# A change to a kernel

A Trainium2 kernel in Tile. Each change is traced through the code before it is run; then its result is given, and at the end why.

## The inputs

From the reference program:

~~~python
D_MODEL = 1024
BATCH = 1
SEQ = 512
DEPTH = 1
PLE_DIM = 256
EPS = 1e-6
GM_WIDTH = 512
GM_GROUPS = 8
GM_CHUNK = 128
HG_HEADS = 4
HG_KEY = 128
HG_VAL = 128
HG_CHUNK = 64
HG_KW = HG_HEADS * HG_KEY
HG_VW = HG_HEADS * HG_VAL
IN_SPLITS = [GM_WIDTH, GM_WIDTH, HG_KW, HG_KW, HG_VW, HG_VW, D_MODEL, D_MODEL]
IN_COLS = sum(IN_SPLITS)
N_GROUPS = 4
EXP_PER_GROUP = 8
N_EXPERTS = N_GROUPS * EXP_PER_GROUP
TOP_K = 2
D_EXPERT = 512
MOE_BLOCK = 128
CHUNK = 64
Q_BLOCK = 128
SB_HEADS = 8
SB_HEAD_DIM = 64
SB_WIDTH = SB_HEADS * SB_HEAD_DIM
GLA_HEADS = 4
GLA_KEY_WIDTH = D_MODEL // 2
GLA_VALUE_WIDTH = D_MODEL
GLA_DK = GLA_KEY_WIDTH // GLA_HEADS
GLA_DV = GLA_VALUE_WIDTH // GLA_HEADS
GLA_GATE_RANK = 16
GLA_GATE_TAU = 16.0
D_FF = 4 * D_MODEL
SPLIT_SIZES = (SB_WIDTH, SB_WIDTH, SB_WIDTH,
               GLA_KEY_WIDTH, GLA_KEY_WIDTH, GLA_VALUE_WIDTH, GLA_VALUE_WIDTH, GLA_GATE_RANK,
               D_MODEL, D_MODEL)
_drawn_inputs = setup_inputs
def setup_inputs(seed=0):
    out = dict(first_inputs(seed))
    for name, value in second_inputs(seed + 1).items():
        if name != "x":
            out[name + "_2"] = value
    return out
def setup_inputs(seed=0):
    import zlib
    import numpy as np
    out = dict(_drawn_inputs(seed))
    spreads = {}
    factors = {'gm_ln_g': 8.0,
     'gm_ln_b': 27.722,
     'hg_lb_param': 4.399,
     'g_ple': 5.382,
     'norm_mix_2': 3.531,
     'b_gate_up_2': 3.983,
     'gla_norm_2': 21.502,
     'norm_mlp_2': 10.646,
     'norm_final_2': 8.046}
    for name, (base, spread) in spreads.items():
        noise = np.random.default_rng([zlib.crc32(name.encode()), seed]).standard_normal(out[name].shape)
        drawn = base * np.exp(spread * noise) if base else spread * noise
        out[name] = __import__('jax').numpy.asarray(drawn.astype(out[name].dtype))
    for name, factor in factors.items():
        out[name] = (out[name] * factor).astype(out[name].dtype)
    return out
~~~

## The kernel

This version passes the check below. Parts that the changes do not touch are left out, as marked.

~~~python
from contextlib import ExitStack, contextmanager
from itertools import chain, cycle
import concourse.bass as bass
import concourse.tile as tile
from concourse import mybir
F32 = mybir.dt.float32
F32R = mybir.dt.float32r
BF = mybir.dt.bfloat16
I32 = mybir.dt.int32
U8 = mybir.dt.uint8
U32 = mybir.dt.uint32
AF = mybir.ActivationFunctionType
OP = mybir.AluOpType
AX = mybir.AxisListType
PSUM = bass.MemoryType.PSUM
P = 128
T = 512
NT = T // P
D = 1024
KD = D // P
EPS = 1e-6
RD = 32.0
RING = 8
TMP = 5
LA = 0
LB = 1
PLE_AT = 9
AHEAD = 9
HI0 = 2048
NEG = -3.0e38
def f32v(ap):
    return ap.bitcast(F32)
def f32r(ap):
    return ap.bitcast(F32R)
class Net:
    def __init__(self, ctx, tc):
        self.ctx, self.tc, self.nc = ctx, tc, tc.nc
        self.cst = ctx.enter_context(tc.tile_pool(name="cst", bufs=1))
        self.ps, self.kind = None, {}
        self.tanh = None
        self.parts = 1
        self.ring = ctx.enter_context(tc.tile_pool(name="ring", bufs=RING))
        self.wk = ctx.enter_context(tc.tile_pool(name="wk", bufs=2))
    def pool(self, name, bufs=1, side="left"):
        return self.tc.tile_pool(name=name, bufs=bufs, side=side, reuse_waits="tile")
    @contextmanager
    def banks(self, **kind):
        self.kind = kind or {"acc": 4, "tr": 2, "m": 2}
        self.trm = cycle(("tr", "m"))
        self.accs = cycle(("acc", "h") if "h" in kind else ("acc",))
        with self.tc.tile_pool(name="ps", bufs=1, space=PSUM, reuse_waits="tile") as self.ps:
            yield
    def bank(self, kind, name, n=1):
        return self.ps.tile([P, 512] if n == 1 else [P, n, 512], F32, tag=kind, bufs=self.kind[kind], name=name)
    def acc(self, name="acc"):
        return self.bank(next(self.accs), name)
    def trp(self, name="trp"):
        return self.bank("tr", name)
    def either(self, name):
        return self.bank(next(self.trm), name)
    def misc(self, name="misc"):
        return self.bank("m", name)
    def tmp(self, name, shape=(P, 512), dt=F32, tag="t", bufs=TMP):
        return self.wk.tile(list(shape), dt, tag=tag, bufs=bufs, name=name)
    def constants(self, a):
        nc, cst = self.nc, self.cst
        X = cst.tile([P, NT, D], F32, name="X")
        self.X = X
        pool = self.ctx.enter_context(self.pool("hs"))
        self.hs = [(pool, "h%d" % i, 1) for i in range(4)]
        self.new_hT()
        n = KD + 4 * KD + 12
        graw = cst.tile([n, P], F32, name="graw")
        nc.sync.dma_start(graw[:KD], a["g_mix"][0].rearrange("(k p) -> k p", p=P))
        self.w0 = [self.ring.tile([P, 4, 512], F32, tag="w", name="wraw") for _ in range(2)]
# ... lines 76 to 79 left out
        self.ss = cst.tile([P, NT, 4], F32, name="ss")
        rows, col = [], {"g_mix": 0}
        n = KD
        for name, src in (("g_ffn", a["g_ffn"][0]), ("g_ple", a["g_ple"][0]),
# ... lines 84 to 86 left out
            k = src.shape[0] // P
            rows.append((n, k, src))
            col[name] = n
            n += k
        for r, k, src in rows:
            nc.sync.dma_start(graw[r:r + k, :], src.rearrange("(k p) -> k p", p=P))
        io = cst.tile([P, P], F32, name="io")
# ... lines 94 to 96 left out
        ident = cst.tile([P, P], F32, name="ident")
        nc.vector.tensor_scalar(ident, io, 0.0, None, op0=OP.is_equal)
        self.ident = ident
        self.graw, self.gc, self.col = graw, cst.tile([P, n], F32, name="gc"), col
        self.r1 = cst.tile([P, NT], F32, name="r1")
        self.mhalf = cst.tile([P, 16], F32, name="mhalf")
        nc.vector.memset(self.mhalf, -0.5)
    def new_hT(self):
        tiles = [slot_tile(s, F32R) for s in self.hs]
        self.hT = [Blocks(tiles, i) for i in range(2)]
    def gains(self, i):
        nc = self.nc
        n = KD if i == 0 else self.graw.shape[0]
        p = self.trp("gp")
        nc.tensor.transpose(p[:, :n], self.graw[:n], self.ident[:n, :n])
        if i:
            nc.vector.tensor_copy(self.gc[:, KD:], p[:, KD:n])
        c0, c1 = ((0, KD), (KD, self.col["lb0"]))[i]
        nc.vector.tensor_scalar(self.gc[:, c0:c1], p[:, c0:c1], RD, None, op0=OP.mult)
    def g(self, name, k):
        c = self.col[name] + k
        return self.gc[:, c:c + 1]
    def bcast_row(self, pool, name, src, n):
        t = pool.tile([P, n], F32, name=name)
        self.nc.sync.dma_start(t, bass.AP(tensor=src.tensor, offset=src.offset, ap=[[0, P], [1, n]]))
        return t
    def rpow(self, out, ms):
        n = ms.shape[1]
        self.nc.gpsimd.tensor_tensor(out, ms, self.mhalf[:, :n], op=OP.pow)
    def split(self, hi, lo, src, scale=1.0, dve=False, pool=None):
        nc = self.nc
        if dve:
            nc.vector.tensor_copy(hi, src)
        else:
            nc.scalar.activation(hi, src, AF.Copy, scale=scale)
        if isinstance(scale, float) and scale == 1.0:
            (pool or nc.vector).tensor_tensor(lo, src, f32v(hi), op=OP.subtract)
        else:
            nc.vector.scalar_tensor_tensor(lo, src, scale, f32v(hi), op0=OP.mult, op1=OP.subtract)
    def split3(self, parts, src, dve=False):
        nc, r = self.nc, self.tmp("r3", src.shape) if src.shape[1] == 512 else self.tmp("r3s", src.shape, tag="r3s", bufs=2)
        if dve:
            nc.vector.tensor_copy(parts[0], src)
        else:
            nc.scalar.activation(parts[0], src, AF.Copy)
        nc.vector.tensor_tensor(r, src, parts[0], op=OP.subtract)
        if dve and src.shape[1] < 512:
            nc.vector.tensor_copy(parts[1], r)
        else:
            nc.scalar.activation(parts[1], r, AF.Copy)
        (nc.gpsimd if dve and src.shape[1] == 512 else nc.vector).tensor_tensor(parts[2], r, parts[1], op=OP.subtract)
    def hilo(self, pool, name, k, n=T):
        return (pool.tile([P, k, n], F32R, name=name + "_h"), pool.tile([P, k, n], F32R, name=name + "_l"))
    def sumsq(self, t, n, x=None, col=0, eng=0):
        nc = self.nc
        x = self.X[:, t, n * 512:(n + 1) * 512] if x is None else x
        out = self.ss[:, t, col + n:col + n + 1]
        jk = self.wk.tile([P, 512], BF, tag="jk", bufs=1, name="jk")
        if eng == 0:
            nc.scalar.activation(jk, x, AF.Square, accum_out=out)
        else:
            nc.vector.scalar_tensor_tensor(jk, x, 1.0, x, op0=OP.mult, op1=OP.mult, accum_out=out)
    def rnorm(self, t):
        st = self.wk.tile([P, 2], F32, tag="st", bufs=8, name="st")
        self.nc.vector.scalar_tensor_tensor(st[:, 0:1], self.ss[:, t, 0:1], D * EPS, self.ss[:, t, 1:2], op0=OP.add,
                                            op1=OP.add)
        self.rpow(st[:, 1:2], st[:, 0:1])
        return st[:, 1:2]
    def step(self, gname, scale=None, dst=None, n=2):
        nc = self.nc
        hT = dst or self.hT
        xs = {}
        def go(t):
            r = (scale or self.rnorm)(t)
            for j in range(2):
                x = self.X[:, t, j * 512:(j + 1) * 512]
                if r is not None:
                    xn = self.tmp("xn")
                    if j:
                        go.ins[j] = nc.scalar.activation(xn, x, AF.Copy, scale=r).ins
                    else:
                        go.ins[j] = nc.vector.tensor_scalar(xn, x, r, None, op0=OP.mult).ins
                    x = xn
                xs[t, j] = x
            if t % n == n - 1:
                for j in range(2):
                    self.turn(gname, hT, [xs[u, j] for u in range(t - n + 1, t + 1)], t - n + 1, j)
        go.ins = [None, None]
        return go
    def turn(self, gname, hT, xs, t, j):
        n = len(xs)
        s = slice(t * P, (t + n) * P)
        m = 4 // n
        for k in range(0, 4, m):
            p = self.trp()
            for i in range(m):
                for u in range(n):
                    self.nc.tensor.transpose(p[:, (i * n + u) * P:(i * n + u + 1) * P],
                                             xs[u][:, (k + i) * P:(k + i + 1) * P], self.ident)
            for i in range(m):
                kk = 4 * j + k + i
                self.split(hT[0][:, kk, s], hT[1][:, kk, s], p[:, i * n * P:(i + 1) * n * P], self.g(gname, kk))
    def wraw(self, src, k, n):
        raw = self.ring.tile([P, k, n], F32, tag="w", name="wraw")
        self.nc.sync.dma_start(raw, src.rearrange("(k p) n -> p k n", p=P))
        return raw
    def wtile(self, src, k, n):
        return self.wsplit(self.wraw(src, k, n), k, n)
    def wsplit(self, raw, k, n, dst=None, pool=()):
        h, l = dst or [self.ring.tile([P, k, n], F32R, tag="w", name=x) for x in ("whi", "wlo")]
        for i in range(0, k, k // self.parts):
            s = slice(i, i + k // self.parts)
            self.split(h[:, s], l[:, s], raw[:, s], pool=self.nc.gpsimd if i in pool else None)
        return h, l
    def mm3(self, out, lh, ll, rh, rl, start, stop, **kw):
        mm = self.nc.tensor.matmul
        mm(out, lhsT=lh, rhs=rh, start=start, stop=False, **kw)
        mm(out, lhsT=lh, rhs=rl, start=False, stop=False, **kw)
        mm(out, lhsT=ll, rhs=rh, start=False, stop=stop, **kw)
    def fm_acc(self, out, w, m, x, nk, start=True, stop=True, k0=0):
        s = slice(m * P, (m + 1) * P)
        for k in range(nk):
            self.mm3(out, w[0][:, k, s], w[1][:, k, s], x[0][:, k0 + k, :], x[1][:, k0 + k, :],
                     start and k == 0, stop and k == nk - 1)
    def tm_acc(self, out, x, t, ws, start=True, stop=True, k0=0):
        s = slice(t * P, (t + 1) * P)
        kk = [(w, k) for w in ws for k in range(w[0].shape[1])]
        for i, (w, k) in enumerate(kk):
            self.mm3(out, x[0][:, k0 + i, s], x[1][:, k0 + i, s], w[0][:, k, :], w[1][:, k, :],
                     start and i == 0, stop and i == len(kk) - 1)
    def exp_ln(self):
        with ExitStack() as order:
            if self.tanh:
                order.enter_context(self.tc.issue_after(self.tanh))
            return self.nc.scalar.preload_act_table_set("natural_log_exp_and_others").ins
    def th1(self, src, name="th"):
        e = self.tmp(name)
        self.tanh = self.nc.scalar.activation(e, src, AF.Tanh, scale=0.5).ins
        return e
# ... lines 236 to 274 left out
def mixer1(N, a, mg):
    nc = N.nc
    w_in = a["w_in"][0]
    with ExitStack() as ctx:
# ... lines 279 to 287 left out
        slots = [(pool, "m%d" % t, 1) for t in range(NT)]
        mT = TileBlocks([slot_tile(s, F32R, (2, KD, P)) for s in slots])
        for c in range(4):
# ... lines 291 to 298 left out
            raw = N.ring.tile([P, 8, 256], F32, tag="w", name="wraw")
# ... lines 300 to 315 left out
def out_proj(N, w, mT, loaded=None, done=None, pool=None):
    nc = N.nc
    for n in range(2):
        def add(t, p):
            xs = N.X[:, t, n * 512:(n + 1) * 512]
            nc.vector.tensor_tensor(xs, p, xs, op=OP.add)
            N.sumsq(t, n)
        if n:
            N.proj_tm(w, n * 512, mT, add, loaded, done=done, pool=pool)
        else:
            N.proj_tm(w, n * 512, mT, add)
def gmlp(N, a, w_in, hT, ya):
    nc = N.nc
    with N.pool("gm") as gm:
        lng = N.bcast_row(gm, "lng", a["gm_ln_g"][0], 512)
        lnb = N.bcast_row(gm, "lnb", a["gm_ln_b"][0], 512)
        bsp = gm.tile([P, 4, P], F32, name="bsp")
# ... lines 333 to 336 left out
        wsp = gm.tile([P, 8, P], F32, name="wsp")
        nc.sync.dma_start(wsp, a["gm_w_sp"][0].rearrange("g t s -> t g s"))
        wspT = gm.tile([P, 8, P], F32, name="wspT")
# ... lines 340 to 346 left out
        v = gm.tile([P, NT, 512], F32, name="v")
        u = gm.tile([P, 4, 512], F32, name="u")
        def ev(t, p):
            nc.scalar.activation(v[:, t, :], p, AF.Gelu_apprx_tanh)
            st = N.wk.tile([P, 12], F32, tag="bn", bufs=4, name="bn")
            nc.vector.bn_stats(st[:, 0:6], v[:, t, :])
            nc.vector.bn_aggr(st[:, 6:8], st[:, 0:6])
            nc.vector.tensor_scalar(st[:, 8:9], st[:, 7:8], EPS, None, op0=OP.add)
            N.rpow(st[:, 9:10], st[:, 8:9])
            nc.vector.tensor_scalar(v[:, t, :], v[:, t, :], st[:, 6:7], st[:, 9:10], op0=OP.subtract, op1=OP.mult)
            nc.vector.tensor_tensor(v[:, t, :], v[:, t, :], lng, op=OP.mult)
            nc.vector.tensor_tensor(v[:, t, :], v[:, t, :], lnb, op=OP.add)
        N.proj_tm(w_in, 512, hT, ev)
        def eu(m, p):
            nc.scalar.activation(u[:, m, :], p, AF.Gelu_apprx_tanh)
# ... lines 362 to 374 left out
def hgrn(N, a, w_in, hT, yb):
    nc = N.nc
    C = 64
    with N.pool("hg") as hg:
        rst = hg.tile([P, T], F32, name="rst")
        nc.vector.memset(rst, 1.0)
        nc.vector.memset(rst[:, 0::C], 0.0)
        ci = hg.tile([P, 64], F32, name="ci")
# ... lines 383 to 385 left out
        cm = hg.tile([P, 64], U8, name="cm")
        cmi = nc.vector.tensor_scalar(cm, ci, 0.0, None, op0=OP.is_ge)
        att = []
        for i in range(2):
            z = hg.tile([P, 4, 64], F32, name=f"att{i}")
            nc.vector.memset(z, 0.0)
            att.append(z)
        vv = hg.tile([P, NT, 512], F32, name="hv")
        G = hg.tile([P, NT, 512], F32, name="hG")
        hgn = N.bcast_row(hg, "hgn", a["hg_norm_g"][0], 512)
        ps = [N.acc() for _ in range(NT)]
        w0 = [[N.ring.tile([P, 4, 512], F32R, tag="w", name=x) for x in ("whi", "wlo")] for _ in range(2)]
# ... lines 398 to 417 left out
        lb = hg.tile([P, 32], F32, name="lb")
# ... lines 419 to 428 left out
        def eg(t, p):
            s = N.th1(p, "og")
            nc.vector.scalar_tensor_tensor(G[:, t, :], s, 1.0, hgn, op0=OP.add, op1=OP.mult)
        wf, wq = {}, {}
        for hp in range(2):
# ... lines 434 to 436 left out
            for m in range(2):
                h = 2 * hp + m
                p = N.acc("pf")
                N.fm_acc(p, wf, m, hT, KD)
                k, s = N.tmp("hk"), N.tmp("hf")
# ... lines 442 to 453 left out
                eb = hg.tile([P, T], F32, tag="heb", bufs=2, name="heb")
# ... lines 455 to 457 left out
                ki = hg.tile([P, T], F32, tag="hki", bufs=2, name="hki")
# ... lines 459 to 468 left out
                ke = hg.tile([P, T], F32, tag="hke", bufs=2, name="hke")
                nc.scalar.activation(ke, pt, AF.Copy)
                eb_.append(eb); ki_.append(ki); ke_.append(ke)
            wq = N.wtile(w_in[:, 1024 + hp * 256:1024 + (hp + 1) * 256], KD, 256)
            for m in range(2):
                p = N.acc("pq")
                N.fm_acc(p, wq, m, hT, KD)
                s = N.th1(p, "hq")
                nc.vector.scalar_tensor_tensor(s, s, 1.0, p, op0=OP.add, op1=OP.mult)
                qd = hg.tile([P, T], F32, tag="hqd", bufs=2, name="hqd")
                nc.vector.scalar_tensor_tensor(qd, s, 0.5, eb_[m], op0=OP.mult, op1=OP.mult)
                qd_.append(qd)
            S_ = []
            for m in range(2):
# ... lines 483 to 491 left out
                S = hg.tile([P, 7, P], F32, tag="hS", bufs=2, name="hS")
                S_.append(S)
                pd = [N.misc("pds0"), N.misc("pds1")]
                for c in range(7):
# ... lines 496 to 510 left out
            for m in range(2):
# ... lines 512 to 525 left out
                st = hg.tile([P, 12], F32, tag="hst", bufs=4, name="hst")
                jk = hg.tile([P, P], F32, tag="jk2", bufs=2, name="jk2")
# ... lines 528 to 531 left out
                y = hg.tile([P, NT, P], F32, tag="hy", bufs=2, name="hy")
# ... lines 533 to 539 left out
CAP = 64
NONE = 4096
NE = 32
class Weights:
    def __init__(self, N, a, slots, runs):
        self.N, self.free, self.i, self.got = N, list(slots), 0, {}
        w1, w3, w2 = a["w1"][0], a["w3"][0], a["w2"][0]
        self.src = []
        def up(w, e):
            self.src += [w[e + i, h * 512:(h + 1) * 512, :].rearrange("(p k) n -> p k n", p=P)
                         for h in range(2) for i in range(2)]
        for e0, e1 in runs:
            up(w1, e0)
            for e in range(e0, e1, 2):
                up(w3, e)
                if e + 2 < e1:
                    up(w1, e + 2)
                if e == NE - 2:
                    self.src += [w2[e + i, :, n * 512:(n + 1) * 512].rearrange("(k p) n -> p k n", p=P)
                                 for n in range(2) for i in range(2)]
                else:
                    self.src += [w2[e + i, h * 256:(h + 1) * 256, :].rearrange("(p k) (c n) -> p (k c) n", p=P, c=2)
                                 for h in range(2) for i in range(2)]
    def fetch(self, n, i=None):
        for i in range(self.i if i is None else i, (self.i if i is None else i) + n):
            slot = self.free.pop(0)
            raw = slot_tile(slot, F32)
            self.N.nc.sync.dma_start(raw, self.src[i])
            self.got[i] = raw, slot
    def next(self):
        i, self.i = self.i, self.i + 1
        if i not in self.got:
            self.fetch(1, i)
        raw, slot = self.got.pop(i)
        self.free.append(slot)
        return raw
    def drop(self, slots):
        for s in slots:
            self.free.remove(s)
def moe(N, a, mg, mixed):
    nc, tc = N.nc, N.tc
    X = N.X
    with ExitStack() as ctx:
        ctx.enter_context(N.banks(acc=2, h=2, tr=2, m=2))
        mo = ctx.enter_context(N.pool("mo"))
        c = {"mo": mo}
        def small(name, shape, dt=F32):
            c[name] = mo.tile(list(shape), dt, name=name)
            return c[name]
        wr = small("wr", [P, KD, 36])
        nc.sync.dma_start(wr[:, :, 0:NE], a["w_exp"][0].rearrange("(k p) n -> p k n", p=P))
        nc.sync.dma_start(wr[:, :, NE:], a["w_grp"][0].rearrange("(k p) n -> p k n", p=P))
        gp = small("gp", [P, 2, 4])
        nc.sync.dma_start(gp, a["g_ffn"][0].rearrange("(h p k) -> p h k", h=2, k=4))
        nc.gpsimd.tensor_scalar(gp, gp, RD, None, op0=OP.mult)
        c["gp"] = gp.rearrange("p h k -> p (h k)")
        small("lg", [P, NT, 40])
        small("m8", [P, NT, 8])
        small("x8", [P, NT, 8])
        small("Mb", [P, NT, NE], BF)
        small("q", [P, 2, NT])
        small("e12", [P, 2, NT])
# ... lines 602 to 610 left out
        c["xd"] = ctx.enter_context(tc.tile_pool(name="xd", bufs=1, space=bass.MemoryType.DRAM)).tile([T, D], F32, name="xd")
        slot = small("slot", [P, 2, NT])
        more = small("more", [P, 1], I32)
        base = small("base", [P, 1])
        nc.gpsimd.iota(small("p2", [P, NE // 2]), pattern=[[4 * CAP, NE // 2]], base=0, channel_multiplier=2,
                       allow_small_or_imprecise_dtypes=True)
        iot = small("iot", [P, P])
        nc.gpsimd.iota(iot, pattern=[[2, P]], base=0, channel_multiplier=0, allow_small_or_imprecise_dtypes=True)
        nc.gpsimd.memset(c["lg"], NEG)
        nc.gpsimd.memset(base, 0.0)
        i32 = small("i32", [P, NE])
        nc.gpsimd.iota(i32, pattern=[[1, NE]], base=0, channel_multiplier=0, allow_small_or_imprecise_dtypes=True)
        two = small("two", [P, P], BF)
        before = small("before", [P, P], BF)
        nc.gpsimd.memset(two, 2.0)
        nc.vector.tensor_scalar(before, N.io, 0.0, 2.0, op0=OP.is_gt, op1=OP.mult)
        for k in range(KD):
            nc.gpsimd.tensor_scalar(wr[:, k, :], wr[:, k, :], N.g("g_ffn", k), None, op0=OP.mult)
        we = ctx.enter_context(N.pool("we"))
        rg = ctx.enter_context(N.pool("rg"))
        rtags = [(rg, "r%d" % i, 1) for i in range(4)]
        tags = [(we, "e%d" % i, 1) for i in range(3)]
        ring = [(N.ring, "w", RING)] * RING
        first = rtags[1:2] + rtags[:1] + rtags[2:] + tags + N.hs[3:] + ring[4:]
        W = Weights(N, a, first, [(0, NE)])
        H = [slot_tile(s, BF, (NT, D)) for s in N.hs[:3]]
        O = small("O", [P, 2, NT, P], BF)
        router = Router(N, mo, H, wr, c)
        def loaded():
            W.fetch(len(first))
        d = Dispatch(N, [(None, O[:, 0])] * 2, c, 0, (), H)
        router.d = d
        mixed(loaded, router.tile)
        W.free = mg[:3] + ring[:4]
        W.fetch(7, len(first))
        xT = slot_tile(mg[3], F32, (2, KD, P))
        bufs = [(xT[:, i], O[:, i]) for i in range(2)]
# ... lines 648 to 650 left out
        def where():
            with N.pool("rt", side="right") as rt, N.tc.issue_after(d.last.ins):
                gating(N, rt, c)
            W.drop(rtags[1:2])
            c["SG"] = slot_tile(rtags[1], F32)
            spread(N, c["SG"], slot, 0)
            spread(N, c["SG"], c["gates"], 2)
        def embed():
            W.drop(tags[1:] + ring[:4])
            next(pl.steps)
        def rest():
            next(pl.steps, 0)
            W.free += ring[:4]
        steps = {PLE_AT + i: lambda: next(pl.steps, 0) for i in range(1, 4)}
        steps.update({-1: where, PLE_AT: embed, PLE_AT + 4: rest})
        xs, pa = experts(N, bufs, c, W, 0, 14, [d], then=steps, H=H)
        over = [s for s in W.free if s not in ring][-3:]
        W.drop(over)
        W.fetch(AHEAD)
        n = nc.values_load(more[:1, 0:1], min_val=0, max_val=7)
        def places():
            r, bad = N.tmp("sr", [P, 2, NT], tag="sr", bufs=1), N.tmp("sbad", [P, 2, NT], tag="sb", bufs=1)
            nc.vector.tensor_scalar(r, c["q"], base, None, op0=OP.subtract)
            nc.vector.scalar_tensor_tensor(slot, c["e12"], 2.0 * CAP, r, op0=OP.mult, op1=OP.add)
            nc.vector.tensor_scalar(bad, r, 0.0, None, op0=OP.is_lt)
            nc.vector.scalar_tensor_tensor(bad, r, 2.0 * CAP, bad, op0=OP.is_ge, op1=OP.add)
            nc.vector.tensor_tensor(slot, slot, bad, op=OP.add)
            spread(N, c["SG"], slot, 0)
        with tc.If(n > 0):
            with tc.For_i(0, n, 1):
                nc.vector.tensor_scalar(base, base, 2.0 * CAP, None, op0=OP.add)
                places()
                xT = slot_tile(over[2], F32, (KD, P))
                experts(N, [(xT, O[:, 0])], c, Weights(N, a, over[:2], [(e, e + 2) for e in range(0, NE, 2)]),
                        0, NE // 2)
            nc.vector.memset(base, 0.0)
            places()
        W.free += over
        experts(N, bufs, c, W, 14, 16, xs, pa, {15: lambda: pl.load(W, rtags), 16: pl.start})
        return pl.finish(tags[:1] + mg)
class Router:
    def __init__(self, N, mo, H, wr, c):
        self.N, self.mo, self.H, self.wr, self.c, self.pl = N, mo, H, wr, c, None
    def half(self, t, j):
        N, nc = self.N, self.N.nc
# ... lines 696 to 700 left out
        x = N.tmp("xr")
        if t == NT - 1 and j:
            nc.vector.tensor_copy(x, p)
        else:
# ... lines 705 to 708 left out
    def parts(self, t, j):
        h = slice(j * 512, (j + 1) * 512)
        self.N.split3([x[:, t, h] for x in self.H], self.N.X[:, t, h], t == NT - 1 and j == 1)
    def tile(self, t):
        N, nc, c = self.N, self.N.nc, self.c
# ... lines 714 to 723 left out
        def st(name, n, dt=F32):
            return self.mo.tile([P, n], dt, tag=name, bufs=2, name=name)
        i32, slot, e12, q = (c[x] for x in ("i32", "slot", "e12", "q"))
# ... lines 727 to 744 left out
            nc.tensor.matmul(pp, lhsT=c["two"], rhs=c["Mb"][:, s, :], start=s == 0, stop=False)
        nc.tensor.matmul(pp, lhsT=c["before"], rhs=Mb, start=t == 0, stop=True)
# ... lines 747 to 760 left out
def gating(N, rt, c):
    nc = N.nc
    m8, x8, lg, gates, q, more = (c[x] for x in ("m8", "x8", "lg", "gates", "q", "more"))
    def st(name, shape, dt=F32):
        return rt.tile([P] + list(shape), dt, name=name)
# ... lines 766 to 786 left out
def slot_tile(slot, dt, shape=(4, 512)):
    pool, tag, bufs = slot
    return pool.tile([P] + list(shape), dt, tag=tag, bufs=bufs, name="w" + tag)
class Blocks:
    def __init__(self, tiles, i):
        self.tiles, self.i = tiles, i
    def __getitem__(self, at):
        p, k, s = at
        return self.tiles[k // 2][p, k % 2 * 2 + self.i, s]
def TileBlocks(tiles):
    return [TileBlock(tiles, i) for i in range(2)]
class TileBlock:
    def __init__(self, tiles, i):
        self.tiles, self.i = tiles, i
    def __getitem__(self, at):
        p, k, s = at
        return self.tiles[s.start // P][p, self.i, k, s.start % P:(s.stop - 1) % P + 1]
def spread(N, out, x, i):
    for k in range(2):
        p = N.trp("sp")
        for t in range(NT):
            N.nc.tensor.matmul(p[:, t * P:(t + 1) * P], lhsT=x[:, k, t:t + 1].to_broadcast([P, P]), rhs=N.ident,
                               start=True, stop=True)
        N.nc.scalar.activation(out[:, i + k, :], p, AF.Copy)
def every(k, n=4):
    return slice(k // n * n * P + k % n, (k // n + 1) * n * P, n)
class Dispatch:
    def __init__(self, N, bufs, c, pi, ts=range(NT), H=None):
        self.N, self.H, self.c, self.n, self.ps = N, H, c, 0, None
        self.pi = pi
        self.xT, self.O = bufs[pi % len(bufs)]
        self.two = len(bufs)
        sg = c["slot"]
        if pi:
            sg = N.tmp("sg", [P, 2, NT], tag="sg", bufs=2)
            N.nc.vector.tensor_scalar(sg, c["slot"], 4.0 * CAP * pi, None, op0=OP.subtract)
        for t in ts:
            self.places(t, sg)
    def places(self, t, sg):
        nc, iot = self.N.nc, self.c["iot"]
        o1 = self.c["mo"].tile([P, P], BF, tag="o1", bufs=2, name="o1")
        nc.vector.tensor_scalar(o1, iot, sg[:, 0, t:t + 1], None, op0=OP.is_equal)
        self.last = nc.vector.scalar_tensor_tensor(self.O[:, t, :], iot, sg[:, 1, t:t + 1], o1, op0=OP.is_equal,
                                                   op1=OP.add)
    def add(self, p, k, t, start=False):
        for i in range(3):
            self.mm = self.N.nc.tensor.matmul(p, lhsT=self.H[i][:, t, every(k)], rhs=self.O[:, t, :],
                                              start=start and i == 0, stop=t == NT - 1 and i == 2, skip_group_check=True)
    def out(self, p, k):
        N, nc = self.N, self.N.nc
        if k % 2:
            nc.scalar.activation(self.xT[:, k, :], p, AF.Copy, scale=self.c["gp"][:, k:k + 1])
        else:
            self.last = nc.vector.tensor_scalar(self.xT[:, k, :], p, self.c["gp"][:, k:k + 1], None, op0=OP.mult)
    def fetch(self):
        self.norm()
        N, nc, c = self.N, self.N.nc, self.c
        idx = c["mo"].tile([P, 1], I32, tag="idx", bufs=2, name="idx")
        nc.vector.tensor_scalar(idx, self.r[:, 3:4], float(NONE), None, op0=OP.add)
        self.xg = c["xg"][:, self.pi % 2, :]
        nc.gpsimd.indirect_dma_start(out=self.xg, out_offset=None, in_=c["xd"][:, :],
                                     in_offset=bass.IndirectOffsetOnAxis(ap=idx[:, 0:1], axis=0),
                                     bounds_check=T - 1, oob_is_err=False)
        return self
    def go(self):
        p = self.N.either("pxT")
        for i in range(4):
            k = self.n + i
            if self.H:
                for t in range(NT):
                    self.add(p[:, i * P:(i + 1) * P], k, t, t == 0 and i == 0)
            else:
                self.mm = self.N.nc.tensor.transpose(p[:, i * P:(i + 1) * P], self.xg[:, every(k)], self.N.ident)
        for i in range(4):
            self.out(p[:, i * P:(i + 1) * P], self.n + i)
        self.n += 4
        if self.n == KD and self.H:
            self.norm()
        return self
    def norm(self):
        N, nc = self.N, self.N.nc
        p = N.either("pr")
        for t in range(NT):
            nc.tensor.matmul(p[:, :6], lhsT=self.O[:, t, :], rhs=self.c["r"][:, t, :], start=t == 0, stop=t == NT - 1)
        r = self.c["mo"].tile([P, 4], F32, tag="rsl%d" % self.two, bufs=4, name="rsl")
        nc.vector.tensor_reduce(r[:, 2:4], p[:, :6].rearrange("p (a b) -> p a b", b=3), axis=AX.X, op=OP.add)
        nc.vector.tensor_scalar(r[:, 0:1], r[:, 2:3], 0.5, None, op0=OP.mult)
        nc.vector.tensor_tensor(r[:, 1:2], r[:, 0:1], r[:, 2:3], op=OP.mult)
        self.r = r
    def first(self, ts):
        if not self.ps:
            self.ps = [self.N.bank(x, "pxT") for x in ("acc", "h")]
        p = [self.ps[k // 4][:, k % 4 * P:(k % 4 + 1) * P] for k in range(KD)]
        for t in ts:
            for k in range(KD):
                self.add(p[k], k, t, t == 0 and k % 4 == 0)
        if t == NT - 1:
            for k in range(KD):
                self.out(p[k], k)
            self.norm()
def experts(N, bufs, c, W, p0, p1, xs=None, pa=None, then={}, H=None):
    nc, tc = N.nc, N.tc
    X = N.X
    two = len(bufs) == 2
    xs, pa = xs or [], pa or []
    def up(x, kept=False, among=None, behind=None):
        p = N.bank("h" if kept else "acc", "pa")
        x.ups, after = [], ExitStack()
        with after:
            if behind:
                after.enter_context(tc.issue_after(behind))
            for h in range(2):
                wt = [W.next() for i in range(2)]
                for k in range(4):
                    kk = 4 * h + k
                    if kk == 6 and among:
                        after.enter_context(tc.issue_after(among(x.ups[-1])))
                    nc.tensor.matmul(p[0:64], lhsT=x.xT[:, kk, :64], rhs=wt[0][:, k, :], start=kk == 0, stop=kk == 7)
                    x.ups.append(nc.tensor.matmul(p[64:128], lhsT=x.xT[:, kk, 64:], rhs=wt[1][:, k, :], start=kk == 0,
                                                  stop=kk == 7).ins)
        return p
    def back(ys, OT, pi):
        while ys:
            n, y = ys.pop(0)
            for t in range(NT):
                pc = N.either("pc")
                for i in range(2):
                    ins = nc.tensor.matmul(pc, lhsT=OT[:, t * P:(t + 1) * P], rhs=y[i], start=i == 0, stop=i == 1).ins
                x = X[:, t, n * 512:(n + 1) * 512]
                nc.vector.tensor_tensor(x, pc, x, op=OP.add)
                if pi == NE // 2 - 1:
                    N.sumsq(t, n)
        return ins
    left = []
    for pi in range(p0, p1):
        last = pi == NE // 2 - 1
        if not two:
            xs = [Dispatch(N, bufs, c, pi).fetch().go().go()]
        if not pa:
            with N.tc.issue_after(xs[0].mm.ins):
                pa.append(up(xs[0]))
        nxt = None
        if two and pi == 0:
            with N.tc.issue_after(xs[0].last.ins):
                xs.append(Dispatch(N, bufs, c, 1, H=H))
            xs[1].go()
        x = xs.pop(0)
        pa.append(up(x))
        behind = None
        if left:
            with tc.issue_after(x.ups[-1]):
                behind = back(*left.pop(0))
        if two and pi == 0:
            xs[0].go()
            c["xg"] = slot_tile(N.hs[0], F32, (2, D))
            nc.gpsimd.memset(c["xg"], 0.0)
            W.free += N.hs[1:3]
            xs.append(Dispatch(N, bufs, c, 2).fetch())
        if -1 - pi in then:
            then[-1 - pi]()
        s = N.tmp("ms")
        nc.scalar.activation(s, pa[0], AF.Tanh, scale=x.r[:, 0:1])
        nc.vector.scalar_tensor_tensor(s, s, 1.0, pa[0], op0=OP.add, op1=OP.mult)
        nc.vector.scalar_tensor_tensor(s, s, x.r[:, 1:2], pa[1], op0=OP.mult, op1=OP.mult)
        nxt = xs[1] if two and len(xs) > 1 else None
        if nxt and pi:
            with tc.issue_after(x.ups[-1]):
                behind = nxt.go().go().mm.ins
        if two and 0 < pi < NE // 2 - 3:
            xs.append(Dispatch(N, bufs, c, pi + 3).fetch())
        pt = N.either("pact")
        def turn(ins):
            with tc.issue_after(ins) if ins else ExitStack():
                for f in range(4):
                    fs = slice(f * P, (f + 1) * P) if last else every(f, 2)
                    ins = nc.tensor.transpose(pt[:, f * P:(f + 1) * P], s[:, fs], N.ident).ins
            if left:
                with tc.issue_after(ins):
                    ins = back(*left.pop(0))
            return ins
        if xs:
            pa = [up(xs[0], True, turn, behind)]
        else:
            pa = turn(None) and []
        if nxt and not pi:
            nxt.go()
        aT = N.tmp("aT").rearrange("p (f s) -> p f s", f=4)
        nc.scalar.activation(aT, pt.rearrange("p (f s) -> p f s", f=4), AF.Copy)
        if pi in then:
            then[pi]()
        if nxt and not pi:
            nxt.go()
            xs.append(Dispatch(N, bufs, c, 3).fetch())
        SG, pv = c["SG"], c["p2"][:, pi:pi + 1]
        OT = N.tmp("OT", dt=F32R)
        nc.vector.tensor_scalar(OT, SG[:, 0, :], pv, None, op0=OP.is_equal)
        nc.vector.scalar_tensor_tensor(OT, SG[:, 1, :], pv, f32v(OT), op0=OP.is_equal, op1=OP.add)
        gs = N.tmp("gsl", [P, 3], tag="gsl", bufs=2)
        for i in range(2):
            jk = N.wk.tile([P, 512], BF, tag="jk", bufs=1, name="jk")
# ... lines 987 to 991 left out
        def second(p, wt, f, i):
            nc.tensor.matmul(p[0:64], lhsT=aT[:, f, 0:64], rhs=wt[0][:, i, :], start=f == 0, stop=f == 3)
            return nc.tensor.matmul(p[64:128], lhsT=aT[:, f, 64:128], rhs=wt[1][:, i, :], start=f == 0, stop=f == 3).ins
        def gated(p, n):
            y = [N.tmp("y", dt=F32R) for i in range(2)]
            N.split(y[0], y[1], p, gs)
            ys.append((n, y))
        if last:
            for n in range(2):
                if n:
                    back(ys, OT, pi)
                    then.get(pi + 1, int)()
                wt = [W.next() for i in range(2)]
                p = N.bank("acc", "py")
                for f in range(4):
                    second(p, wt, f, f)
                gated(p, n)
        else:
            p = [N.bank("acc", "py") for n in range(2)]
            for h in range(2):
                wt = [W.next() for i in range(2)]
                for n in range(2):
                    for k in range(2):
                        ins = second(p[n], wt, 2 * h + k, 2 * k + n)
                    if h:
                        gated(p[n], n)
        if pi < p1 - 1:
            left += [([y], OT, pi) for y in ys]
        else:
            back(ys, OT, pi)
    return xs, pa
class Ple:
    def __init__(self, N, a, slots):
        self.N, self.a = N, a
        self.steps = self.early(slots)
    def early(self, slots):
        N, a, nc = self.N, self.a, self.N.nc
        self.pw = [slot_tile(s, F32, (2, D)) for s in slots]
        praw = N.ring.tile([P, NT, 256], F32, tag="w", name="praw")
# ... lines 1031 to 1033 left out
        pT = N.ring.tile([P, 2, 2, T], F32R, tag="w", name="pT")
# ... lines 1035 to 1041 left out
        for t in range(NT):
            if t % 2 == 0:
                yield
            for n in range(2):
                ns = slice(n * 512, (n + 1) * 512)
                p = N.bank("acc", "pw")
                N.tm_acc(p, pT, t, [(w[0][:, :, ns], w[1][:, :, ns])])
                nc.scalar.activation(self.pw[t // 2][:, t % 2, ns], p, AF.Copy)
    def load(self, W, slots):
        N, w = self.N, self.a["w_pg"][0]
        W.drop(N.hs[1:] + [s for s in slots if s in W.free])
        W.fetch(4)
        self.slots = slots
        self.raws = [N.wraw(w[q * 512:(q + 1) * 512, :512], 4, 512) for q in range(2)]
    def halve(self, q):
        N = self.N
        return N.wsplit(self.raws[q], 4, 512, [slot_tile(s, F32R) for s in N.hs[2 * q:2 * q + 2]])
    def turn(self, t, j):
        self.N.turn("g_ple", self.xT, [self.N.X[:, u, j * 512:(j + 1) * 512] for u in range(t, t + 2)], t, j)
    def start(self):
        self.N.parts = 4
        blocks = [slot_tile(r, F32R) for r in self.slots]
        self.xT = [Blocks(blocks, i) for i in range(2)]
        self.turn(0, 0)
        self.w0 = [self.halve(0)]
    def finish(self, pool):
        N, a, nc, X = self.N, self.a, self.N.nc, self.N.X
# ... lines 1069 to 1074 left out
        def first(t):
            self.turn(t, 1)
            for u in range(t, t + 2):
                r = N.tmp("rh", [P, 1], tag="rh", bufs=8)
                nc.vector.tensor_scalar(r, N.rnorm(u), 0.5, None, op0=OP.mult)
                rh.append(r)
        first(0)
        w0.append(self.halve(1))
        last = None
        for n in range(2):
            if n:
                N.new_hT()
                last = N.step("norm_mix_2", lambda t: final_scale(N, t), n=2)
            ns = slice(n * 512, (n + 1) * 512)
            def ev(t, p):
                x = X[:, t, ns]
                th = N.tmp("thp")
                nc.scalar.activation(th, p, AF.Tanh, scale=rh[t])
                nc.vector.scalar_tensor_tensor(th, th, 1.0, self.pw[t // 2][:, t % 2, ns], op0=OP.add, op1=OP.mult)
                nc.vector.scalar_tensor_tensor(x, th, 0.5, x, op0=OP.mult, op1=OP.add)
                N.sumsq(t, n)
                nc.vector.tensor_tensor(x, x, gf[:, ns], op=OP.mult)
                N.sumsq(t, n, col=2)
# ... lines 1098 to 1101 left out
        N.parts = 1
        return lambda: last(NT - 1)
def final_scale(N, t):
    nc = N.nc
    r1 = N.r1[:, t:t + 1]
    nc.vector.tensor_scalar(r1, N.rnorm(t), RD, None, op0=OP.mult)
    st = N.wk.tile([P, 4], F32, tag="st4", bufs=4, name="st4")
    nc.vector.tensor_tensor(st[:, 0:1], N.ss[:, t, 2:3], N.ss[:, t, 3:4], op=OP.add)
    nc.vector.tensor_scalar(st[:, 0:1], st[:, 0:1], r1, r1, op0=OP.mult, op1=OP.mult)
    nc.vector.tensor_scalar(st[:, 0:1], st[:, 0:1], D * EPS, None, op0=OP.add)
    N.rpow(st[:, 1:2], st[:, 0:1])
    nc.vector.tensor_tensor(st[:, 2:3], st[:, 1:2], r1, op=OP.mult)
    return st[:, 2:3]
def mixer2(N, a, lead=None):
# ... lines 1116 to 1118 left out
    with ExitStack() as ctx:
# ... lines 1120 to 1123 left out
        gv = p2.tile([P, NT, 512], F32, name="gv")
        low = p2.tile([16, T], F32, name="low")
        fq = p2.tile([P, 2, T], F32, name="fq")
        sticks(N, a, w_in, hT, osb, gv, low, fq, bk, lead)
        ctx.enter_context(N.banks())
        with N.pool("pog", side="right") as p3:
            og = p3.tile([P, KD, T], F32, name="og")
# ... lines 1131 to 1135 left out
        with N.pool("pmx", side="right") as p5:
            mx = p5.tile([P, KD, T], F32, name="mx")
# ... lines 1138 to 1158 left out
        with N.pool("pwo", side="right") as p5:
            step = N.step("norm_mlp_2")
            out_proj(N, a["w_out_2"][0], hT, done=step,
                     pool=(p5.tile([P, 4, 512], F32R, tag="wo", bufs=4, name="wo") for _ in range(4)))
            return lambda: step(NT - 1)
FILL = ((1, 0, 1), (1, 0, 1), (1, 0, 1), (3, 1, 1))
def sticks(N, a, w_in, hT, osb, gv, low, fq, bk, lead):
    nc = N.nc
    with N.pool("sb") as sb, ExitStack() as ctx:
        v = sb.tile([P, NT, 512], F32, name="sv")
        def ev(t, p):
            nc.scalar.activation(v[:, t, :], p, AF.Copy)
        q, k, last = [], [], []
        def eq(m, p):
            x = sb.tile([P, T], F32, tag="sq", bufs=4, name="sq")
            nc.scalar.activation(x, p, AF.Copy, scale=0.125)
            q.append(x)
        def ek(m, p):
            x = sb.tile([P, T], F32, tag="sk", bufs=4, name="sk")
            ins = nc.scalar.activation(x, p, AF.Copy)
            k.append(x)
            return ins
        N.proj_tm(w_in, 1024, hT, ev, lead={LB: lead})
# ... lines 1182 to 1186 left out
        ctx.enter_context(N.banks(acc=1, po=1, pz=3))
# ... lines 1188 to 1214 left out
        N.parts = 2
        tri = sb.tile([P, P], F32R, name="tri")
        z0 = N.tmp("z0")[:, :1]
        one = sb.tile([P, 1], F32R, name="one")
# ... lines 1219 to 1222 left out
        def pair(c):
            po = prev = None
            for tiles in ((2, 3), (1,), (0,)):
# ... lines 1226 to 1236 left out
                e = sb.tile([P, 2, T], F32, tag="se", bufs=3, name="se")[:, :, :n]
# ... lines 1238 to 1241 left out
                def diag(x):
                    return x.rearrange("p h (b t) -> p h b t", t=P)[:, :, 0::2, :] if nd == 2 else x[:, :, None, :P]
# ... lines 1244 to 1246 left out
                sp = [sb.tile([P, 2, T], F32R, tag="sp" + x, bufs=2, name="sp")[:, :, :n] for x in "hl"]
# ... lines 1248 to 1251 left out
                else:
                    later = [sb.tile([P, 2, T - P], F32R, tag="sr" + x, bufs=1, name="sr")[:, :, :n - P] for x in "hl"]
# ... lines 1254 to 1264 left out
                w = sb.tile([P, 2, T], F32, tag="sw", bufs=2, name="sw")[:, :, :n]
# ... lines 1266 to 1280 left out
        ins = nc.scalar.preload_act_table_set("natural_log_exp_and_others")
# ... lines 1282 to 1284 left out
        N.parts = 1
def gla(N, a, w_in, hT, og, v, low, fq):
    nc = N.nc
    N.parts = 2
    with N.pool("gla") as gp:
        rst = gp.tile([P, T], F32, name="rst2")
        nc.gpsimd.memset(rst, 1.0)
        nc.vector.memset(rst[:, 0::P], 0.0)
        masks = gp.tile([P, 8, P], U8, name="msk")
# ... lines 1294 to 1308 left out
        sc = gp.tile([P, 2, T], F32, name="sc")
# ... lines 1310 to 1312 left out
        wgu = gp.tile([16, 512], F32, name="wgu")
        nc.sync.dma_start(wgu, a["w_gate_up_2"][0])
        nb = gp.tile([P, 4], F32, name="nbg")
        nc.vector.tensor_scalar(nb, N.gc[:, N.col["b_gate_up_2"]:N.col["b_gate_up_2"] + 4], -1.0, None, op0=OP.mult)
        for hp in range(2):
            fk = gp.tile([P, 2, T], F32, tag="fk", bufs=2, name="fk")
            y = gp.tile([P, 2, T], F32, tag="gy", bufs=1, name="gy")
            b = gp.tile([P, 2, T], F32, tag="gb", bufs=1, name="gb")
            tot = gp.tile([P, 1024], F32, tag="gt", bufs=1, name="gt")
            def eq(m, p):
                nc.scalar.activation(fq[:, m, :], p, AF.Copy, scale=float(P) ** -0.5)
            def ek(m, p):
                nc.scalar.activation(fk[:, m, :], p, AF.Copy)
            if hp:
                fq = gp.tile([P, 2, T], F32, name="fq")
# ... lines 1328 to 1355 left out
            def level(l):
                for m in range(2):
                    pl = N.trp("psc")
                    for c in range(NT):
                        cs = slice(c * P, (c + 1) * P)
                        nc.tensor.matmul(pl[:, cs], lhsT=fk[:, m, cs], rhs=fq[:, m, cs], start=True, stop=True)
                    nc.vector.copy_predicated(sc[:, m, :].rearrange("p (c t) -> p c t", t=P),
                                              masks[:, l, None, :].to_broadcast([P, NT, P]),
                                              pl.rearrange("p (c t) -> p c t", t=P))
# ... lines 1365 to 1380 left out
            G = gp.tile([P, NT, 512], F32, tag="gG", bufs=1, name="gG")
            def ev(t, p):
                nc.scalar.activation(v[:, t, :], p, AF.Copy)
            def eg(t, p):
                th = N.th1(p, "thg")
                nc.vector.scalar_tensor_tensor(th, th, 1.0, p, op0=OP.add, op1=OP.mult)
                nc.vector.tensor_tensor(G[:, t, :].rearrange("p (a d) -> p a d", a=2),
                                        th.rearrange("p (a d) -> p a d", a=2),
                                        gn[:, None, :].to_broadcast([P, 2, 256]), op=OP.mult)
# ... lines 1390 to 1392 left out
            for m in range(2):
                h = 2 * hp + m
                hs = slice(m * 256, (m + 1) * 256)
                S = None
                st = gp.tile([P, 12], F32, tag="gst", bufs=4, name="gst")
                pos = []
                for c in range(NT):
# ... lines 1400 to 1406 left out
                    if c < NT - 1:
                        pd = N.misc("pds")
                        nc.tensor.matmul(pd[:, :256], lhsT=fk[:, m, cs], rhs=v[:, c, hs], start=True, stop=True)
                        Sn = gp.tile([P, 256], F32, tag="gS", bufs=4, name="gS")
# ... lines 1411 to 1415 left out
                        S = Sn
                    jk = gp.tile([P, 256], BF, tag="jk3", bufs=2, name="jk3")
# ... lines 1418 to 1429 left out
def mlp(N, a, out, lead=None):
    nc = N.nc
    X = N.X
    with ExitStack() as ctx:
        ctx.enter_context(N.banks())
        pa = ctx.enter_context(N.pool("act"))
        act = pa.tile([P, 32, T], F32, name="act")
        def ev(m, p):
            r = N.tmp("rl")
            nc.scalar.activation(r, p, AF.Relu)
            nc.vector.scalar_tensor_tensor(act[:, m, :], p, 0.0, r, op0=OP.max, op1=OP.mult)
# ... lines 1441 to 1444 left out
        accs = [[N.acc("pf") for n in range(2)] for t in range(2)] + [[N.trp("pf") for n in range(2)],
                                                                     [N.misc("pf") for n in range(2)]]
        w2 = a["w_ff2_2"][0]
        steps = [[c] for c in range(14)] + [[14, 15]]
        for cc in steps:
            ws, hls = [], []
            for c in cc:
                ws.append(N.wtile(w2[c * 256:(c + 1) * 256, :], 2, D))
                hl = [pj.tile([P, 2, T], F32R, tag="j" + x, bufs=2, name="j" + x) for x in "hl"]
# ... lines 1454 to 1470 left out
def block1(N, a):
    with ExitStack() as mg:
        mT, slots = mixer1(N, a, mg)
        def mixed(loaded, done):
            out_proj(N, a["w_out"][0], mT, loaded, done)
            done(NT - 1)
        return moe(N, a, slots, mixed)
def run_all(N, a, out):
    N.constants(a)
    lead = block1(N, a)
    lead = mixer2(N, a, lead)
    mlp(N, a, out, lead)
def blocks_kernel(tc, a, out):
    with ExitStack() as ctx:
        N = Net(ctx, tc)
        run_all(N, a, out[0])
_INS = ['x', 'p', 'g_mix', 'w_in', 'gm_ln_g', 'gm_ln_b', 'gm_w_sp', 'gm_b_sp', 'w_up_a', 'hg_lb_param', 'hg_norm_g', 'w_up_b', 'w_out', 'g_ffn', 'w_grp', 'w_exp', 'w1', 'w3', 'w2', 'g_ple', 'w_pg', 'w_ple', 'g_final', 'norm_mix_2', 'w_in_2', 'w_gate_up_2', 'b_gate_up_2', 'gla_norm_2', 'w_proj_sb_2', 'w_proj_gla_2', 'w_out_2', 'norm_mlp_2', 'w_ff1_2', 'w_ff2_2', 'norm_final_2']
_OUTS = [((1, 512, 1024), 'float32')]
def kernel(**inputs):
# ... lines 1490 to 1494 left out
    for name in _INS:
        v = _np.ascontiguousarray(inputs[name])
        arrays[f"in_{name}_dram"] = v
        args[name] = nc.dram_tensor(f"in_{name}_dram", v.shape, mybir.dt.from_np(v.dtype), kind="ExternalInput").ap()
    outs = []
    for i, (shape, dtype) in enumerate(_OUTS):
        outs.append(nc.dram_tensor(f"out_{i}_dram", shape, F32, kind="ExternalOutput").ap())
# ... lines 1502 to 1507 left out
~~~

## The check

Each version is built for the chip and then run in the instruction-level simulator with its race detector on. The run must end, and the outputs must be finite and agree with the reference within bounds. A version can fail by a data race, a semaphore race, a deadlock, NaN or inf, wrong values, a read of memory that it has not written, or a refusal by the build. The simulator fills memory that was never written with NaN and refuses most reads of bytes that still belong to an earlier tile. Tile gives a tile its slot at its first write; tiles of one tag take their slots in the order in which the code first writes them, while other ready work may be reordered; a deadlock over slots is found when the kernel is built.

## Change 1, to the kernel above

~~~diff
--- before.py
+++ after.py
@@ -47,7 +47,7 @@
     def banks(self, **kind):
         self.kind = kind or {"acc": 4, "tr": 2, "m": 2}
         self.trm = cycle(("tr", "m"))
-        self.accs = cycle(("acc", "h") if "h" in kind else ("acc",))
+        self.accs = cycle(["acc"] * self.kind["acc"] + ["h"] * self.kind.get("h", 0))
         with self.tc.tile_pool(name="ps", bufs=1, space=PSUM, reuse_waits="tile") as self.ps:
             yield
     def bank(self, kind, name, n=1):
@@ -551,9 +551,12 @@
         for e0, e1 in runs:
             up(w1, e0)
             for e in range(e0, e1, 2):
-                up(w3, e)
+                if e1 - e0 == 2 or e < NE - 2:
+                    up(w3, e)
                 if e + 2 < e1:
                     up(w1, e + 2)
+                    if e + 2 == NE - 2:
+                        up(w3, e + 2)
                 if e == NE - 2:
                     self.src += [w2[e + i, :, n * 512:(n + 1) * 512].rearrange("(k p) n -> p k n", p=P)
                                  for n in range(2) for i in range(2)]
@@ -580,7 +583,7 @@
     nc, tc = N.nc, N.tc
     X = N.X
     with ExitStack() as ctx:
-        ctx.enter_context(N.banks(acc=2, h=2, tr=2, m=2))
+        ctx.enter_context(N.banks(acc=3, h=1, tr=2, m=2))
         mo = ctx.enter_context(N.pool("mo"))
         c = {"mo": mo}
         def small(name, shape, dt=F32):
@@ -931,9 +934,10 @@
                 xs.append(Dispatch(N, bufs, c, 1, H=H))
             xs[1].go()
         x = xs.pop(0)
-        pa.append(up(x))
+        if len(pa) < 2:
+            pa.append(up(x))
         behind = None
-        if left:
+        if left and not last:
             with tc.issue_after(x.ups[-1]):
                 behind = back(*left.pop(0))
         if two and pi == 0:
@@ -960,14 +964,16 @@
                 for f in range(4):
                     fs = slice(f * P, (f + 1) * P) if last else every(f, 2)
                     ins = nc.tensor.transpose(pt[:, f * P:(f + 1) * P], s[:, fs], N.ident).ins
-            if left:
+            while left:
                 with tc.issue_after(ins):
                     ins = back(*left.pop(0))
             return ins
         if xs:
             pa = [up(xs[0], True, turn, behind)]
+            if two and pi == NE // 2 - 2:
+                pa.append(up(xs[0]))
         else:
-            pa = turn(None) and []
+            pa = turn(ins if last and two else None) and []
         if nxt and not pi:
             nxt.go()
         aT = N.tmp("aT").rearrange("p (f s) -> p f s", f=4)
~~~

### Trace

1. The hunks, in the diff's order.
 - `banks`: `accs` becomes a cycle over `["acc"] * n + ["h"] * n_h`. This affects the tags that `N.acc` asks for.
 - `Weights`: `up(w3, e + 2)` moves ahead of w2(e) when `e + 2 == NE - 2`, and w3 is skipped at e = 30 of a long run. This alters the order of the weight DMAs.
 - `moe`: banks go from acc=2, h=2 to acc=3, h=1, still 8 banks with tr=2 and m=2.
 - `experts`, top: `up(x)` runs only if `len(pa) < 2`; the early `back` is dropped when `last`. This touches `left`, the "acc" tag and, through the `y` tiles, the "t" tag of `wk`.
 - `turn`: `if left` becomes `while left`. At pi = 14 of the two-buffer run a second `up(xs[0])` is added. At the last pair, `turn` receives `ins`.

2. Do the bank cycles still name existing tags? The default kind gives four "acc" entries, the same tag as before. `banks(acc=1, po=1, pz=3)` gives one "acc". In `moe` the cycle is acc, acc, acc, h, matching 3 + 1 buffers. `Dispatch.first` takes one "acc" and one "h", and both tags exist. The sum 3 + 1 + 2 + 2 is 8 banks of 2 KiB, which the Trainium skill's page on PSUM gives as the whole of a partition. This closes.

3. Does the weight list match consumption? For the run (0, 32), e = 0 gives w1(0), w3(0), w1(2), w2(0). At e = 14: w3(14), w1(16), w2(14). At e = 28: w3(28), w1(30), w3(30), w2(28). At e = 30: only w2(30).
 Consumption at pi = 14 is `pa.append(up(x))` for w3(28), `up(xs[0], True, turn, behind)` for w1(30), the new `up(xs[0])` for w3(30), then `second` for w2(28). At pi = 15, `len(pa)` is 2, so no `up`, and then w2(30). They match.
 For the short runs, `e1 - e0 == 2` always emits w3, and neither `e + 2 < e1` nor its inner line fires. With one buffer `pa` holds one entry at the test, so w1, w3, w2 are read in that order. The orders agree in both uses.

4. Do the accumulator banks suffice at pi = 14? `pa[0]` comes from pi = 13 in "h". `up(x)` takes one "acc", read by the `scalar_tensor_tensor` that forms `s`. The kept `up` needs the single "h" bank: its old holder is read by the Tanh and by the next Vector instruction, both ahead of it and neither waiting on it.
 The extra `up` takes a second "acc", live until pi = 15. The two "py" banks take the third, and the first once `s` is formed. At pi = 15 the two py banks come after `s` has read `pa[1]`. No bank cycle shows here.

5. Are names bound? `turn(ins if last and two else None)` evaluates `ins` only at pi = 15 of the call starting at 14, where pi = 14 has bound it by `ins = second(...)`. `x.ups` for dispatch 15 was set by its two `up` calls, and the only later reader, `if nxt and pi`, is skipped because `xs` is empty. This closes.

6. Dropping the early `back` moves the release of `y` tiles. Does the "t" tag of `wk` still have a slot for `s` at the last pair? `def tmp(self, name, shape=(P, 512), dt=F32, tag="t", bufs=TMP)` with `TMP = 5` gives five slots. The users in a pair are `s = N.tmp("ms")`, `aT = N.tmp("aT")`, `OT = N.tmp("OT", dt=F32R)`, and two tiles per `gated`: `y = [N.tmp("y", dt=F32R) for i in range(2)]`, called twice. That is seven tiles over five slots; `gsl` and `jk` have tags of their own.

7. Count the slots at an ordinary pair, such as pi = 7. The previous pair left OT(6), y0 hi, y0 lo, y1 hi, y1 lo: five live tiles, since `left += [([y], OT, pi) for y in ys]` defers both backs.
 `behind = back(*left.pop(0))` comes before `s` and its matmuls are the last readers of y0 hi and lo, so two slots come free. `s` takes one. `turn` transposes `s`, then the other `back` frees y1 hi, y1 lo and OT(6). After that aT, OT(7) and the new y tiles fit. The old order works because one `back` precedes `s`.

8. Count at pi = 15 after the change. The call starting at 14 has `left` empty on entry, because the earlier call ended pi = 13 with `back(ys, OT, pi)`. At pi = 14, 14 < 15 holds, so both entries go to `left`. s(14) is released after its transposes and aT(14) after the `second` matmuls; OT(14) and four y tiles stay live, all five slots.
 At pi = 15, `if left and not last` is false, so neither entry is drained. The next "t" tile is `s`, first written by `nc.scalar.activation(s, pa[0], AF.Tanh, scale=x.r[:, 0:1])`. It needs a slot that only a `back` can free.

9. Can a `back` run before `s`? Both are now only in `turn`, after four `nc.tensor.transpose(pt[...], s[:, fs], N.ident)`, and under `with tc.issue_after(ins)` with `ins` the last of those transposes. Each `back` matmul is on the Tensor queue, so each carries an edge behind a transpose that reads `s`. Reordering of ready work cannot lift that edge.
 The cycle is: `s` waits for a slot; the slot waits for the last reader of y(14) or OT(14), a `back` matmul; that matmul waits for the transpose; the transpose waits for `s`. No other line between pi = 14's `gated` and this point drains `left`: `then` holds only keys 15 and 16 in this call, called after `s`, and `nxt` is None.

10. Does the one-buffer path inside `tc.If(n > 0)` meet the same? It runs pairs 0 to 15 with `left` filled by pair 14. At 15, `not last` again blocks the early `back`, `turn(None)` transposes `s` first, and both backs follow under `issue_after(ins)`. `N.tmp("ms")` again finds OT and four y tiles live, so the same cycle stands, written even earlier in the code. It does not depend on whether the branch is taken, since the slots are assigned at build.

11. Could one of the five slots be free after all? OT(14) is `lhsT` of every `back` matmul, and each `back` reads both y[0] and y[1] of its entry. Each tile has a pending reader. The parts left out (lines 987-991, the gate scale) cannot release these tiles before their later readers, and a further "t" tile there would only add pressure.

12. Weighing: the weight order, banks and names hold. The five-slot tag "t" is full when `s` of the last pair asks for a slot, and the only releases stand behind transposes of that same `s`. This holds on every schedule and is met while slots are assigned. The forecast is a deadlock over slots, found by the build.

Verdict before the run: it deadlocks (chance of passing: 3 in 100).

### Result

The version deadlocked.

~~~text
DeadlockException: Deadlock detected!
Tile ms_8748 (needed by I-8749, InstActivation from kernel.py::952) is waiting for a slot of tag 't' of pool 'wk' (bufs=5); all of that tag's slots are held by OT_8609, y_8640, y_8641, y_8648, y_8649.
Tile wm0_8841 (needed by I-8842, InstDMACopy from kernel.py::570) is waiting for a slot of tag 'm0' of pool 'mg' (bufs=1); all of that tag's slots are held by wm0_8800.
Tile wm1_8843 (needed by I-8844, InstDMACopy from kernel.py::570) is waiting for a slot of tag 'm1' of pool 'mg' (bufs=1); all of that tag's slots are held by wm1_8802.
If the tiles on a line above must be live at the same time, raise bufs= for their tag or give some of them another tag.
  line 1508, in kernel: with tile.TileContext(nc) as tc:
~~~

## Trying a fix

Steps 8 to 10 found this: the first message line's holders, OT_8609 and y_8640, y_8641, y_8648, y_8649, fill the five slots of tag 't', so ms_8748 waits. The wm0 and wm1 lines likely follow inside step 10's one-buffer call, behind `s`. One `back` must precede `s`.

~~~diff
--- before.py
+++ after.py
@@ -938,5 +938,5 @@
             pa.append(up(x))
         behind = None
-        if left and not last:
+        if left:
             with tc.issue_after(x.ups[-1]):
                 behind = back(*left.pop(0))
~~~

One entry of `left` is drained behind `x.ups[-1]` again, which frees two y tiles before `s`; the remaining `back` frees the other y tiles and OT after the transposes. At pair 15 `x.ups` is already set by the moved `up`. The prefetch, weight order, banks and ordered `turn` stay. The risk is a second fault hidden in the two-buffer tail or in the projections that share three acc banks and one h bank. Chance of passing: 85 in 100.

The patched version passed the check.

The run confirms that draining one entry before `s` removes the deadlock, and the patched version passes with the prefetch, weight order and banks kept; it was not run on a chip. The patch cures the fault and gives up the last pair's postponed early `back`. "One `back` must precede `s`" is too strong: a sixth slot, or a tag of its own for that tile, would also break the cycle, if space allows. Neither was tried.

## Why change 1 failed

A slot comes free only after the last access to its tile. So a new tile of a full tag needs one release that does not wait, directly or through other instructions, for that new tile; here the releases stood behind its readers. This follows from the way slots are released, together with the `issue_after(ins)` edges.

Before the change, `if left:` protected these lines: the early `back` ran behind `x.ups[-1]`, not behind the transposes of `s`, and gave back two `y` slots in every pair that had deferred work.

On a chip. The build stops while the instructions are being ordered, so no program exists and nothing reaches a chip.

The trace in hindsight. Steps 8 to 10 decided it, and they hold on the point that matters: five held slots, and every release behind a read of `s`. Step 10's one-buffer loop is likely the instance reported.

Step 9 is false in "with `ins` the last of those transposes" for the second entry: `ins = back(*left.pop(0))` rebinds `ins`, so the second `back` is behind the first one's last matmul. The cycle stands.

Step 1 is false in "At the last pair, `turn` receives `ins`": only with two buffers; otherwise it receives `None`, as step 10 has it.

Step 5 is false in "the only later reader": the code's early `back` also reads `x.ups[-1]`. At the last pair `not last` skipped it, and the patched version reads it there again. Step 8 gives a wrong reason for the empty `left`: `left = []` is set anew in every call of `experts`. Neither changes the forecast.

The patched version keeps acc=3, h=1, the new cycle, the weight order and the second `up` at pi = 14. Its pass bears out, for the check, that the banks and names of steps 2, 4 and 5 serve, and the weight order of step 3 in the two-buffer calls. The values of the one-buffer loop are tested only if `n > 0` in the run, which nothing printed shows.

To carry over. When a change postpones the drain of deferred work, count the live tiles of each tag at the next first write, and, where the tag is full, check that at least one release does not wait, directly or through other instructions, for that new tile. Do so in every call of the shared function, the one-buffer loop included.
